# A change to a kernel

A Trainium2 kernel in raw Bass. Each change is traced through the code before it is run; then its result is given, and at the end why.

## The inputs

From the reference program:

~~~python
D_MODEL = 1024
BATCH = 1
SEQ = 512
DEPTH = 2
N_MIXERS = 2
N_LAYERS_A = (DEPTH + 1) // 2
N_LAYERS_B = DEPTH // 2
FOX_HEADS = 16
FOX_HEAD_DIM = D_MODEL // FOX_HEADS
Q_BLOCK = 128
FOX_IN = 4 * D_MODEL + FOX_HEADS
RET_HEADS = 4
RET_QK_DIM = D_MODEL // RET_HEADS
RET_V_DIM = 2 * D_MODEL // RET_HEADS
RET_CHUNK = 128
RET_IN = 2 * RET_HEADS * RET_QK_DIM + 2 * RET_HEADS * RET_V_DIM
N_GROUPS = 4
EXPERTS_PER_GROUP = 8
N_EXPERTS = N_GROUPS * EXPERTS_PER_GROUP
TOP_K = 2
EXPERT_FF = D_MODEL // 2
MOE_BLOCK = 128
EPS = 1e-6
NEG_INF = -1e30
ROPE_BASE = 10000.0
F32 = jnp.float32
GRID_W = 64
CTX_LEN = 256
ROPE_THETA = 10000.0
NORM_EPS = 1e-6
HEAD_DIM = 64
A_HEADS = 8
A_KV_HEADS = 2
A_WINDOW = 128
A_BLOCK = 128
B_HEADS = 8
B_Q_LORA = 384
B_KV_LORA = 256
B_NOPE = 64
B_ROPE = 32
B_V = 64
B_BLOCK = 128
C_HEADS = 16
C_KH = 8
C_KW = 16
A_WIDTH = A_HEADS * HEAD_DIM
A_KV_WIDTH = A_KV_HEADS * HEAD_DIM
B_WIDTH = B_HEADS * B_V
AB_MIX = A_WIDTH + B_WIDTH
def setup_inputs(seed=0):
    out = dict(first_inputs(seed))
    for name, value in second_inputs(seed + 1).items():
        if name != "x":
            out[name + "_2"] = value
    return out
def setup_inputs(seed=0):
    import zlib
    import numpy as np
    out = dict(_drawn_inputs(seed))
    spreads = {}
    factors = {'ret_gn_gain': 5.112,
     'norm_mix': 3.351,
     'router_group_b': 4.847,
     'router_expert_b': 5.041,
     'norm_final': 2.852,
     'ctx_2': 2.843,
     'ada_b_2': 7.329,
     'norm_g_2': 8.0,
     'a_sink_2': 8.0,
     'b_q_norm_g_2': 8.0,
     'b_w_uq_2': 4.763,
     'b_kv_norm_g_2': 8.0,
     'c_rpb_2': 7.887}
    for name, (base, spread) in spreads.items():
        noise = np.random.default_rng([zlib.crc32(name.encode()), seed]).standard_normal(out[name].shape)
        drawn = base * np.exp(spread * noise) if base else spread * noise
        out[name] = __import__('jax').numpy.asarray(drawn.astype(out[name].dtype))
    for name, factor in factors.items():
        out[name] = (out[name] * factor).astype(out[name].dtype)
    return out
~~~

## The kernel

This version passes the check below. Parts that the changes do not touch are left out, as marked.

~~~python
from contextlib import ExitStack
import numpy as np
import concourse.bass as bass
from concourse import mybir
F32 = mybir.dt.float32
U32 = mybir.dt.uint32
ALU = mybir.AluOpType
ACT = mybir.ActivationFunctionType
AXX = mybir.AxisListType.X
P = 128
D = 1024
KC = D // P
SEQ, CTX = 512, 256
NT, NCT = SEQ // P, CTX // P
NTA = NT + NCT
BANK = 512
EPS = 1e-6
NEG = -1e30
FOX_H, DH = 16, 64
# ... lines 20 to 66 left out
        for at, fn in ((at_cos, np.cos), (at_sin, np.sin)):
# ... lines 68 to 80 left out
    for at, name in ((V_MIX, "norm_mix"), (V_FFN, "norm_ffn"), (V_NG, "norm_g_2"), (V_C, "c_2"), (V_CC, "c_ctx_2"),
                     (V_GN, "ret_gn_gain"), (V_BQ, "b_q_norm_g_2"), (V_BKV, "b_kv_norm_g_2"), (V_END, "ada_b_2")):
# ... lines 83 to 90 left out
    at = GRID - 1 - n // 2
    wide[:, :, at:at + n] = rpb
    return np.stack([wide[:, :, GRID - 1 - q:2 * GRID - 1 - q] for q in range(GRID)], 1)
def build(nc, io):
    ctx = ExitStack()
    with ctx:
        def sb(name, shape, dt=F32):
            return ctx.enter_context(nc.sbuf_tensor(name, shape, dt))
# ... lines 99 to 103 left out
        def dram(name, shape):
            return nc.dram_tensor(name, shape, F32, kind="Internal").ap()
        H = sb("H", [P, NT, D])
# ... lines 107 to 130 left out
        psum = ctx.enter_context(nc.psum_tensor("psum", [P, 8 * BANK], F32))
# ... lines 132 to 136 left out
        def bank(i, n=BANK, p=P):
            return psum[0:p, i * BANK:i * BANK + n]
        def region(at, *shape):
            n = int(np.prod(shape))
            assert at + n <= arena_f, (at, shape)
            v = arena[:, at:at + n]
            names = "abcd"[:len(shape)]
            if len(shape) == 1:
                return v
            return v.rearrange(f"p ({' '.join(names)}) -> p {' '.join(names)}",
                               **{m: s for m, s in zip(names, shape)})
        class Count:
            def __init__(self, name):
                self.sem, self.n = sem(name), 0
            def on(self, ins):
                self.n += 1
                ins.then_inc(self.sem, 1)
# ... lines 154 to 163 left out
            def add(cls, *pieces):
                u = len(cls.units)
                cls.units.append(pieces)
                cls.per[u % RING] += 16 * len(pieces)
                cls.value.append(cls.per[u % RING])
                return u
# ... lines 170 to 185 left out
        class Stage:
# ... lines 187 to 192 left out
            def inline(self):
                timeline.remove(self)
                return self
            def s(self, name):
                return sem(f"{self.kind or self.tag}_{name}")
            def at(self, name):
                return sum(x.totals().get(name, 0) for x in self.earlier)
            def till(self, name, k):
                return self.s(name), self.at(name) + k
            def pe(self, pe): pass
# ... lines 203 to 205 left out
            def sp(self, sp): pass
        class Start(Stage):
            ZERO = rt[:, 0:8, :].rearrange("p a b -> p (a b)")
            def act(self, act):
                act.dma_start(cols[:, 0:V_END], io["vectors"][:, 0:V_END]).then_inc(self.s("vec"), 16)
                act.dma_start(adab[:, :], io["vectors"][:, V_END:V_END + 48]).then_inc(self.s("vec"), 16)
                act.dma_start(sinkb[:, :], io["vectors"][:, V_END + 48:V_END + 56]).then_inc(self.s("vec"), 16)
# ... lines 213 to 222 left out
            def sp(self, sp):
                for t in range(NT):
                    sp.dma_start(H[:, t, :], io["x"][0, t * P:(t + 1) * P, :]).then_inc(self.s(f"rows{t}"), 16)
                    if t == 0:
                        sp.dma_start(cst[:, :], io["consts"]).then_inc(self.s("const"), 16)
        def clear_blocks(sp):
            sp.dma_start(HC[:, :, :], io["ctx_2"][0].rearrange("(t p) d -> p t d", p=P)).then_inc(sem("start_context"), 16)
# ... lines 230 to 305 left out
            def pe(self, pe):
                pe.wait_ge(self.s("rows_a"), self.at("rows_a") + self.totals()["rows_a"])
                if self.side > 1:
                    pe.wait_ge(self.s("rows_v"), self.at("rows_v") + self.totals()["rows_v"])
                for c in range(self.chunks):
                    for t in range(self.tiles):
                        i = pe.transpose(bank(c % 8)[:, t * P:(t + 1) * P], self.scaled[:, t, c * P:(c + 1) * P], ident)
                    i.then_inc(self.s("turned"), 1)
# ... lines 314 to 333 left out
            def pe(self, pe):
                for g in range(2):
                    self.rows_there(pe, g)
                    for c in range(KC):
                        for t in range(2):
                            i = pe.transpose(bank(4 * g + c // 2)[:, c % 2 * 2 * P + t * P:c % 2 * 2 * P + (t + 1) * P],
                                             self.row(2 * g + t)[:, c * P:(c + 1) * P], ident)
                        if c % 2:
                            i.then_inc(self.s("turned"), 1)
                for g in range(2):
                    pe.wait_ge(self.s("rstd"), self.at("rstd") + g + 1)
                    pe.wait_ge(self.s("rows_a"), self.at("rows_a") + 3 + g)
                    pe.matmul(bank(2 + g, 2 * P), ones, self.DIAG[:, g, :], start=True, stop=True).then_inc(self.s("spread"), 1)
# ... lines 347 to 416 left out
        class Products(Stage):
# ... lines 418 to 426 left out
            def __init__(self, tag, width=8, on=None):
                super().__init__(tag)
                self.on = range(width) if on is None else on
                self.jobs, self.count, self.banks, self.holder, self.width = [], {"v": 0, "a": 0, "p": 0}, 0, {}, width
                self.fills = 0
            def job(self, eng, fill, take, units=(), release=(), n_banks=1, after=(), scratch=False, onto=None, needs=()):
                self.count[eng] += 1
                self.fills += 1
                if release:
                    self.weights.freed[units[0]] = (self.s("filled"), self.at("filled") + self.fills)
                if onto:
                    bs = onto["banks"]
                else:
                    bs = [self.on[(self.banks + i) % self.width] for i in range(n_banks)]
                    self.banks += n_banks
                j = dict(eng=eng, fill=fill, take=take, units=units, banks=bs, release=release,
                         k=self.count[eng], scratch=scratch, index=self.fills, needs=needs, filled=(),
                         after=[*after, *(self.holder[b] for b in bs if b in self.holder)])
                for b in bs:
                    self.holder[b] = j
                self.jobs.append(j)
                return j
            def side(self, eng, take, units=(), filled=(), needs=()):
                self.count[eng] += 1
                j = dict(eng=eng, fill=None, take=take, units=units, banks=(), k=self.count[eng], scratch=False,
# ... lines 452 to 457 stand in the diff
                for j in self.jobs[first:last]:
                    if not j["fill"]:
                        continue
                    for a in j["after"]:
# ... lines 462 to 468 stand in the diff
                    eng.wait_ge(self.s("taken_" + who), self.at("taken_" + who) + self.count[who])
            def drains(self, eng, who, first=0, last=None):
                for j in self.jobs[first:last]:
                    if j["eng"] == who:
                        if j["fill"]:
                            eng.wait_ge(self.s("filled"), self.at("filled") + j["index"])
                        else:
                            for u in j["units"]:
                                self.weights.wait(eng, u)
                        for f in j["filled"]:
                            eng.wait_ge(self.s("filled"), self.at("filled") + f["index"])
                        for n in j["needs"]:
# ... lines 481 to 487 stand in the diff
                    pool.wait_ge(self.s("taken_p"), self.at("taken_p") + self.count["p"])
            def dve(self, dve):
                self.drains(dve, "v")
            def act(self, act):
# ... lines 492 to 497 stand in the diff
                for c in range(k):
                    i = pe.matmul(ps[0][0:cols_[1] - cols_[0], 0:ntok], w[:, c, cols_[0]:cols_[1]],
                                  x[:, c, tok:tok + ntok], start=(c == 0), stop=(c == k - 1))
                return i
            return fill
        def mm_R(u, at, k, n, c0, width, x, t, weights=Weights):
            def fill(pe, ps):
                w = weights.view(u, at, k, n)
                for c in range(k):
                    i = pe.matmul(ps[0][:, 0:width], x[:, c, t * P:(t + 1) * P], w[:, c, c0:c0 + width],
                                  start=(c == 0), stop=(c == k - 1))
                return i
            return fill
        def turn(srcs):
            def fill(pe, ps):
# ... lines 513 to 516 left out
            return fill
        def copy_out(side, dst, scale=None):
            def take(eng, ps):
# ... lines 520 to 528 left out
        def act_out(dst, func):
            def take(eng, ps):
# ... lines 531 to 545 left out
        class Sevens:
# ... lines 547 to 580 left out
            def fill(self, A, B, tokens_first, onto=False):
                def fill(pe, ps):
# ... lines 583 to 589 left out
            def unit(self, u, tokens_first, out=None, scale=None, func=None, then=None, lead=False, hook=None, post=None, early=None, when=None):
# ... lines 591 to 605 left out
                def taker(s, m, plus):
                    if hook:
                        return lambda dve, ps: hook(dve, s, m, view(ps), plus)
                    def take(dve, ps):
# ... lines 610 to 615 left out
                def finish(s, m, made):
                    if post:
                        post(s, m, made)
                    if func:
                        def take(act, ps):
# ... lines 621 to 665 left out
        class OutProj(Stage):
# ... lines 667 to 680 left out
            def jobs(self):
# ... lines 682 to 686 left out
            def pe(self, pe):
                Weights.wait(pe, self.u)
                if self.ready:
                    pe.wait_ge(*self.ready)
                w = Weights.view(self.u, 0, self.k, D)
                for n, (t, half) in enumerate(self.jobs()):
                    if n >= 4:
                        pe.wait_ge(self.s("added"), self.at("added") + n - 3)
                    for c in range(self.k):
                        i = pe.matmul(bank(self.bank0 + n % 4), self.x[:, c, t * P:(t + 1) * P],
                                      w[:, c, half * BANK:(half + 1) * BANK], start=(c == 0), stop=(c == self.k - 1))
                    i.then_inc(self.s("filled"), 1)
                    if n in self.gates():
                        self.spread(pe, n)
# ... lines 701 to 709 left out
            def dve(self, dve):
# ... lines 711 to 716 left out
                for n, (t, half) in enumerate(self.jobs()):
                    self.between(dve, n)
                    dve.wait_ge(self.s("filled"), self.at("filled") + n + 1)
                    dst = self.row(t)[:, half * BANK:(half + 1) * BANK]
                    if self.layer is None:
                        dve.tensor_tensor(dst, bank(self.bank0 + n % 4), dst, ALU.add).then_inc(self.s("added"), 1)
                        continue
# ... lines 724 to 727 left out
                    g = self.gate[:, int(t >= NT), half * BANK:(half + 1) * BANK]
                    dve.tensor_tensor(self.tmp[:, n % 2, :], bank(self.bank0 + n % 4), g, ALU.mult).then_inc(self.s("added"), 1)
            def pool(self, pool):
                if self.layer is None:
                    return
                for n, (t, half) in enumerate(self.jobs()):
                    dst = self.row(t)[:, half * BANK:(half + 1) * BANK]
                    pool.wait_ge(self.s("added"), self.at("added") + n + 1)
                    pool.tensor_tensor(dst, self.tmp[:, n % 2, :], dst, ALU.add).then_inc(self.s("summed"), 1)
            def act(self, act):
                for g in self.gates():
                    act.wait_ge(self.s("spread"), self.at("spread") + g + 1)
                    act.activation(self.gate[:, g, :], psum[:, 6 * BANK:8 * BANK], ACT.Copy).then_inc(self.s("gate"), 1)
        class Attend(Stage):
            kind = "attend"
# ... lines 743 to 748 stand in the diff
                self.P = region(0, 4, 768)
                self.PT = region(3072, 2, 2, 6, P)
                self.parts, self.unit, self.first, self.pairs = [], [], [0], []
                self.more(heads, nq, window, scores, keys, v, out)
            def more(self, heads, nq, window, scores, keys, v, out):
                self.parts.append((window, scores, keys, v, out, nq))
                k = len(self.parts) - 1
                for pair in range(heads // 2):
                    self.pairs.append((k, pair, len(self.unit)))
                    for r in range(2 * nq):
                        self.unit.append((k, 2 * pair + r % 2, r // 2))
                        self.first.append(self.first[-1] + (len(keys(r // 2)) + 3) // 4)
                self.units = len(self.unit)
                self.depth = 4 if all(self.window(n)[1] <= BANK for n in range(self.units)) else 2
# ... lines 763 to 778 left out
            def steps(self):
                return range(self.units + self.LAG + 3)
            def s_at(self, n, c0, c1):
                at = n % self.depth * (4 * BANK // self.depth)
                return psum[:, at + c0:at + c1]
            def pe(self, pe):
                for n in self.steps():
                    if n < self.units:
                        if n >= self.depth:
                            pe.wait_ge(self.s("exp"), self.at("exp") + n - self.depth + 1)
                        k, h, i = self.unit[n]
                        masks = self.add(i) if self.add and self.masks_on_pe else []
                        for c0, c1, lhsT, rhs in self.parts[k][1](h, i):
                            here = [a for a in masks if c0 <= a[0] < c1]
                            ins = pe.matmul(self.s_at(n, c0, c1), lhsT, rhs, start=True, stop=True)
                            for m0, m1, mask in here:
                                ins = pe.matmul(self.s_at(n, m0, m1), ident, mask, start=False, stop=True,
                                                skip_group_check=True)
                        ins.then_inc(self.s("scored"), 1)
                    u = n - self.LAG
                    if 0 <= u < self.units:
# ... lines 800 to 805 stand in the diff
                    earlier = [g[0] for w in (u - 1, u - 2) if w >= 0 for g in self.groups(w) if g[1] == b]
                    if earlier:
                        pe.wait_ge(self.s("pt"), self.at("pt") + earlier[0] + 1)
                    for j in range(k):
                        i = pe.transpose(bank(b)[:, j * P:(j + 1) * P], self.P[:, u % 4, (k0 + j) * P:(k0 + j + 1) * P], ident)
                    i.then_inc(self.s("turned"), 1)
            def weigh(self, pe, m):
# ... lines 813 to 823 stand in the diff
                for n in self.steps():
                    u = n - self.LAG
                    if 0 <= u < self.units:
                        m = u // 2
                        if m >= 2:
# ... lines 829 to 847 left out
            def maximum(self, dve, n):
                k, h, i = self.unit[n]
                adds = self.add(i) if self.add and not self.masks_on_pe and k == 0 else []
                for c0, c1, a in adds:
                    ins = dve.tensor_tensor(self.s_at(n, c0, c1), self.s_at(n, c0, c1), a, ALU.add)
                if adds:
                    dve_step.then(dve, ins)
                ins = dve.tensor_reduce(sm[:, 0, n:n + 1], self.s_at(n, *self.window(n)), AXX, ALU.max, negate=True)
                if self.sink:
                    dve_step.then(dve, ins)
                    ins = dve.tensor_tensor(sm[:, 0, n:n + 1], sm[:, 0, n:n + 1], self.nsink[:, h:h + 1], ALU.min)
                return ins
            def dve(self, dve):
                ends = {(self.pairs + [(0, 0, self.units)])[p + 1][2]: p for p in range(len(self.pairs))}
                for n in self.steps():
# ... lines 863 to 865 left out
                    if 1 <= n <= self.units:
                        self.normalise(dve, n - 1)
                    u = n - self.LAG - 1
                    if u in ends:
                        p = ends[u]
# ... lines 871 to 877 stand in the diff
                rs = sm[:, 1, n:n + 1]
                if self.sink:
                    dve_step.then(dve, dve.tensor_tensor(rs, rs, sm[:, 3, n:n + 1], ALU.add))
                dve_step.then(dve, dve.reciprocal(sm[:, 2, n:n + 1], rs))
                p = self.P[:, n % 4, 0:hi - lo]
                dve.tensor_scalar(p, p, sm[:, 2, n:n + 1], None, ALU.mult).then_inc(self.s("norm"), 1)
        class Sinks(Attend):
# ... lines 885 to 899 left out
        def seven_proj(tag, halves, w, layer):
            p = Products(tag)
            us = [Weights.add((0, KC, BANK, w[:, BANK * b:BANK * (b + 1)])) for b in range(2)]
# ... lines 903 to 911 left out
            def spread_gate():
                for half in range(2):
                    def fill(pe, ps, half=half):
# ... lines 915 to 938 left out
                def add(s, m, made, b=b):
                    if b and s != m:
                        return
                    dst = place_of(b, s, m)
                    added[b, s, m] = p.side("p", lambda pool, ps: pool.tensor_tensor(dst, TMP[:, 2 * s + m], dst, ALU.add), needs=[made])
# ... lines 944 to 947 left out
        class LastProj(OutProj):
            Y, G, JUNK = region(4096, NT, D), region(8192, D), region(9216, D)
            def act(self, act):
                act.dma_start(self.G, io["final_g_2"].partition_broadcast(P)).then_inc(sem("last_gain"), 16)
                super().act(act)
                for t in range(NT):
# ... lines 954 to 956 left out
                    act.activation(self.JUNK, H[:, t, :], ACT.Square, accum_out=st[:, 0, t:t + 1]).then_inc(sem("last_squared"), 1)
            def sp(self, sp):
                Weights.load(sp, self.unit)
                for t in range(NT):
                    sp.wait_ge(sem("last_made"), t + 1)
                    sp.dma_start(io["out"][0, t * P:(t + 1) * P, :], self.Y[:, t, :]).then_inc(sem("last_stored"), 16)
                sp.wait_ge(sem("last_stored"), 16 * NT)
            def made(self, dve, t):
# ... lines 965 to 968 left out
                dve.scalar_tensor_tensor(self.Y[:, t, :], H[:, t, :], r, self.G, ALU.mult, ALU.mult).then_inc(sem("last_made"), 1)
# ... lines 970 to 986 left out
        class RouteProj(OutProj):
# ... lines 988 to 1041 left out
            def pe(self, pe):
                if self.ready:
                    pe.wait_ge(*self.ready)
                Weights.wait(pe, self.u)
# ... lines 1046 to 1086 left out
            def act(self, act):
# ... lines 1088 to 1091 left out
                def take(t, halves):
# ... lines 1093 to 1097 left out
                def scale(g):
                    act.wait_ge(*self.n("rstd", g + 1))
                    act.wait_ge(*self.n("squared", 2 * g + 2))
                    for t in range(2 * g, 2 * g + 2):
                        act.activation(self.rows[:, t, :], H[:, t, :], ACT.Copy, scale=st[:, 3, t:t + 1]).then_inc(self.r("rowed"), 1)
# ... lines 1103 to 1121 left out
            A = rt[:, 2:4, :].rearrange("p k (t e) -> p k t e", t=NT)
# ... lines 1123 to 1189 left out
            def place(self, dve, g):
# ... lines 1191 to 1214 left out
                def add(n):
                    t, half = self.jobs()[n]
                    dst = H[:, t, half * BANK:(half + 1) * BANK]
                    dve.wait_ge(self.s("filled"), self.at("filled") + n + 1)
                    dve.tensor_tensor(dst, bank(self.bank0 + n % 4), dst, ALU.add).then_inc(self.s("added"), 1)
# ... lines 1220 to 1320 left out
            def add(cls, *pieces):
                u = len(cls.units)
                cls.units.append(pieces)
                cls.per[u % 2] += 16 * len(pieces)
                cls.value.append(cls.per[u % 2])
                return u
# ... lines 1327 to 1416 left out
        class ContextMixing(ContextLane):
            W0 = ContextLane.W0
            ZT, QA = region(W0, KC, CTX), region(W0 + 2048, 4, CTX)
            KA, VA = region(W0 + 3072, CTX), region(W0 + 3328, NCT, P)
            CQT, CKVT, VB = region(W0 + 3584, 3, CTX), region(W0 + 4352, 2, CTX), region(W0 + 4864, NCT, 256)
            PX, PTX = region(W0 + 5376, 2, NCT, CTX), region(W0 + 6400, 2, NCT, CTX)
            KR = region(W0 + 7424, CTX)
            CQ, CKV = (region(W0 + 7680, Q_LORA), region(W0 + 4352, Q_LORA)), region(W0 + 4864, NCT, KV_LORA)
            ROWS, JUNK = region(W0 + 2048, NCT, D), region(W0 + 4096, D)
# ... lines 1426 to 1429 left out
            def jobs(self):
# ... lines 1431 to 1442 left out
                for n in range(4):
                    def take(act, ps, n=n):
# ... lines 1445 to 1449 left out
                    p.job("a", mm_T(uq[n // 2], 0, KC, 256, (n % 2 * P, n % 2 * P + P), X, 0, CTX, CW), take, units=(uq[n // 2],),
                          release=(1,) if n % 2 else ())
                p.job("v", mm_T(ukv, 0, KC, 256, (0, P), X, 0, CTX, CW), copy_out("v", self.KA), units=(ukv,))
                for t in range(NCT):
                    p.job("v", mm_R(ukv, 0, KC, 256, P, P, X, t, CW), copy_out("v", self.VA[:, t, :]), units=(ukv,),
                          release=(1,) if t else ())
# ... lines 1456 to 1459 left out
                for t in range(NCT):
                    p.job("v", mm_R(ucq, 0, KC, 256, 0, 256, X, t, CW), copy_out("v", self.CQ[t][:, 0:256]), units=(ucq,),
                          release=(1,) if t else ())
# ... lines 1463 to 1471 left out
                for t in range(NCT):
                    p.job("v", mm_R(uc, 0, KC, 256, 0, 256, X, t, CW), copy_out("v", self.CKV[:, t, :]), units=(uc,),
                          release=(1,) if t else ())
# ... lines 1475 to 1552 left out
            def steps(self, e, part):
                if 11 <= e < 21:
                    return [(e - 11, 0, 8)] if part else []
                if 24 <= e < 27:
                    return [(8 + 2 * (e - 24) + part, 8, 12)]
                if 28 <= e < 31:
                    return [(12 + 2 * (e - 28) + part, 12, 16)]
                return []
            def attend_pe(self, pe, n, h0, h1):
                if n < h1:
# ... lines 1563 to 1567 left out
                    ins.then_inc(self.heads.s("scored"), 1)
# ... lines 1569 to 1666 left out
            def act(self, act, e, part):
                if part:
# ... lines 1669 to 1672 left out
                    self.first.drains(act, "a", *in_share(e, 5, 11, 11))
                    self.latent.drains(act, "a", *in_share(e, 11, 21, 11))
# ... lines 1675 to 1682 left out
                    if e == 23:
                        self.rotary(act)
                        self.second[0].drains(act, "a")
                    if e == 27:
# ... lines 1687 to 1689 left out
                        self.second[1].drains(act, "a")
# ... lines 1691 to 1694 left out
            def dve(self, dve, e, part):
                if part:
# ... lines 1697 to 1700 left out
                    self.first.drains(dve, "v", *in_share(e, 5, 11, 11))
                    self.latent.drains(dve, "v", *in_share(e, 11, 21, 11))
# ... lines 1703 to 1706 left out
                    if e == 23:
                        self.second[0].drains(dve, "v")
                    if e == 27:
                        dve.wait_ge(self.s("kept"), 16 * 4)
                        self.second[1].drains(dve, "v")
# ... lines 1712 to 1719 left out
        class ContextValues(ContextLane):
            W0 = ContextLane.W0
            ZT, GATE, DIAG = region(W0, KC, CTX), region(W0 + 2048, D), region(W0 + 3072, KC, P)
            TMP, ROWS, JUNK = region(W0 + 4096, 2, 256), region(W0 + 4608, NCT, D), region(W0 + 6656, D)
            KC_, VC = region(W0 + 2048, KC, CTX), region(W0, NCT, D)
            def jobs(self):
# ... lines 1726 to 1735 left out
                for q in range(4):
                    u = CW.add((0, KC, 256, wo[:, 256 * q:256 * (q + 1)]))
                    for t in range(NCT):
                        def take(dve, ps, q=q, t=t):
# ... lines 1740 to 1758 left out
            def pe(self, pe, e, part):
                if not part:
                    return
                if e == 5:
                    pe.wait_ge(self.s("fetched"), 16)
                self.out.pe(pe, *in_share(e, 5, 13, 10))
                if e == 14:
                    self.out.all_taken(pe)
                    self.norm_pe(pe, self.ROWS)
                if e == 15:
                    self.normed(pe)
                self.last.pe(pe, *in_share(e, 15, 27, 16))
            def act(self, act, e, part):
# ... lines 1772 to 1775 left out
                self.out.drains(act, "a", *in_share(e, 5, 13, 10))
# ... lines 1777 to 1781 left out
                self.last.drains(act, "a", *in_share(e, 15, 27, 16))
                if e == 16:
                    act.wait_ge(*self.norm.till("rows_a", 1))
                    act.dma_start(HC[:, 0, :], io["norm_final"].partition_broadcast(P)).then_inc(sem("second_gain"), 16)
# ... lines 1786 to 1789 left out
            def dve(self, dve, e, part):
# ... lines 1791 to 1798 left out
                self.out.drains(dve, "v", *in_share(e, 5, 13, 10))
# ... lines 1800 to 1803 left out
                self.last.drains(dve, "v", *in_share(e, 15, 27, 16))
# ... lines 1805 to 1809 left out
        class Experts(Stage):
# ... lines 1811 to 1842 left out
            def s(self, name):
                return sem(f"{self.tag if name[:2] == 'x_' else self.kind}_{name}")
# ... lines 1845 to 1863 left out
            def sp(self, sp):
                for v in (0, 1, 3, 4, 5, 6, 2, 7, *range(self.SLOTS, 3 * NE)):
                    e, what = divmod(v, 3)
                    if v < RING:
                        sp.wait_ge(*Weights.freed[self.base + v - RING])
# ... lines 1869 to 2012 left out
            def lay_late(self, dve):
                dve.wait_ge(self.s("late_turned"), self.at("late_turned") + 1)
                dve.tensor_copy(self.XG[1], psum[:, 2 * BANK:4 * BANK]).then_inc(self.s("late_laid"), 1)
# ... lines 2016 to 2108 left out
            def pool(self, pool):
# ... lines 2110 to 2119 left out
                with pool.If(n > 0):
# ... lines 2121 to 2129 left out
                    for n, (t, k) in enumerate((t, k) for t in range(NT) for k in range(2)):
# ... lines 2131 to 2137 left out
                        pool.tensor_tensor(H[:, t, :], row, H[:, t, :], ALU.add).then_inc(self.s("x_done"), 1)
                        pool.wait_ge(self.s("x_done"), 2 * n + 3)
        class CombineNorm(RawNorm):
            JUNK = region(3 * NT * D, D)
# ... lines 2142 to 2149 left out
            def act(self, act):
                for t in range(NT):
# ... lines 2152 to 2154 left out
                    act.activation(self.JUNK, H[:, t, :], ACT.Square, accum_out=st[:, 0, t:t + 1]).then_inc(self.s("squares"), 1)
# ... lines 2156 to 2164 left out
        class CombineNorms(RawNorm):
            Z = region(2 * NT * D, NT, D)
            G, JUNK = HC[:, 0, :], region(13312, D)
# ... lines 2168 to 2190 left out
            def dve(self, dve):
                dve.wait_ge(sem("second_gain"), 16)
                for t in range(NT):
                    dve.wait_ge(*self.experts.summed(t + 1))
                    dve.tensor_tensor(self.Z[:, t, :], H[:, t, :], self.G, ALU.mult).then_inc(self.s("rows_v"), 1)
# ... lines 2196 to 2205 left out
            def scale_rows(self, pool):
                pool.wait_ge(sem("first_root"), 1)
                for t in range(NT):
                    pool.tensor_scalar(H[:, t, :], self.Z[:, t, :], s2[:, 1, t:t + 1], None, ALU.mult).then_inc(sem("first_root"), 1)
                pool.wait_ge(sem("first_root"), NT + 1)
        class FoxProducts(Products):
# ... lines 2212 to 2217 left out
            def sp(self, sp):
                for u in self.us:
                    Weights.load(sp, u)
                if not self.half:
                    clear_blocks(sp)
# ... lines 2223 to 2236 left out
            def dve(self, dve):
                if not self.half:
                    self.drains(dve, "v", 0, self.lead)
# ... lines 2240 to 2247 left out
                self.drains(dve, "v", self.lead)
            def act(self, act):
                if not self.half:
                    tmp = self.tmp[0:FOX_H]
                    self.drains(act, "a", 0, self.lead)
# ... lines 2253 to 2256 left out
                self.drains(act, "a", self.lead)
        def use_units(stage, *us):
            def sp(eng):
                for u in us:
                    Weights.load(eng, u)
            stage.sp = sp
# ... lines 2263 to 2270 left out
        class FetchingProducts(Products):
            pairs = ()
            norms = None
            def pool(self, pool):
# ... lines 2275 to 2277 left out
                pool.wait_ge(done["act"], place(self.tag))
# ... lines 2279 to 2288 left out
        def modulation(p, unit, layer, q):
            x = M_ROWS[:, q % 2, :]
            def fill(pe, ps):
# ... lines 2292 to 2298 left out
            def take(dve, ps):
# ... lines 2300 to 2307 left out
            return lambda: p.job("v", turn([x]), take, after=[rows])
        def fox():
            QT, KT = region(12288, 8, SEQ), region(16384, 8, SEQ)
            V, GT = region(20480, NT, 512), region(22528, 4, SEQ)
# ... lines 2312 to 2314 left out
            norm.slack = {(e, other): 1 for e in ("pe", "act", "dve", "pool") for other in done}
            w = io["fox_w_in"][0]
            def small(pool):
                pool.dma_start(wr[:, :, 0:FOX_H], w[:, 4 * D:4 * D + FOX_H].rearrange("(c p) g -> p c g", p=P)).then_inc(sem("forget_w"), 16)
                pool.dma_start(bf[0:FOX_H], io["fox_b_f"][0].unsqueeze(1)).then_inc(sem("forget_w"), 16)
                pool.wait_ge(sem("forget_w"), 32)
# ... lines 2321 to 2327 stand in the diff
                    us.append(Weights.add((0, KC, 512, w[:, D * i + 512 * g:D * i + 512 * (g + 1)])))
                    if i < 3:
                        ms.append(Weights.add((0, KC, 512, io["ada_w_2"][0][:, 512 * (3 * g + i):512 * (3 * g + i + 1)])))
                p.us = [u for pair in zip(us, ms) for u in pair] + us[3:]
                if not g:
                    p.behind(norm)
                sevens.begin(p).weight_sums(us[0], tokens=True, eng="v")
                def forget(p=p):
                    def fill(pe, ps):
# ... lines 2337 to 2340 left out
                    p.job("v", fill, lambda eng, ps: eng.tensor_scalar(z[0:FOX_H], ps[0][0:FOX_H, :], bf[0:FOX_H], None, ALU.add))
                    p.lead = len(p.jobs)
                for i, (dst, scale) in enumerate(((QT, DH ** -0.5), (KT, None))):
                    def out(s, m, dst=dst):
                        return [(dst[0:64, 4 * m + hh:4 * m + hh + 3:2, 256 * s:256 * (s + 1)], lambda x, hh=hh: x[64 * hh:64 * (hh + 1)])
                                for hh in range(2)]
                    sevens.unit(us[i], False, out, scale=scale, then=lambda u=us[i + 1]: sevens.weight_sums(u), lead=(i == 0),
                                early=forget if i == g == 0 else None)
                    if i:
                        turned()
                    turned = modulation(p, ms[i], 0, 3 * g + i)
                sevens.unit(us[2], True, whole(V), then=lambda: sevens.weight_sums(us[3]))
                turned()
                turned = modulation(p, ms[2], 0, 3 * g + 2)
# ... lines 2355 to 2367 stand in the diff
            tag = ("n0", "fa1", "fa1", "fa1", None)[i]
            return tag and place(tag)
        def free_in_retention(i):
            return place("rn3")
        def moe(layer, after):
            route = next(stage for stage in timeline if stage.tag == ("fo1", "ro3")[layer])
            lane = ContextValues("late", 1) if layer else ContextMixing("early", 0)
            experts = Experts(f"ex{layer}", layer, after, route, lane.inline())
# ... lines 2376 to 2380 left out
        R_BN, R_MV = region(24000, NT, 6), region(24064, NT, 2)
        class Retain(Stage):
# ... lines 2383 to 2385 left out
            def __init__(self, tag, h, inner, lead, first):
                super().__init__(tag)
                self.h, self.inner, self.lead, self.first = h, inner, lead, first
            def sp(self, sp):
                self.inner.sp(sp)
            def pe(self, pe):
                for j in range(NT):
                    for c in range(2):
                        i = pe.matmul(bank(j, SEQ - j * P), R_K[:, c, j * P:(j + 1) * P], R_Q[:, c, j * P:SEQ],
                                      start=(c == 0), stop=(c == 1))
                    i.then_inc(self.s("scored"), 1)
                for i in range(NT):
                    pe.wait_ge(self.s("decayed"), self.at("decayed") + i + 1)
                    for j in range(i + 1):
                        m = pe.matmul(bank(4 + i), R_ST[:, j, (i - j) * P:(i - j + 1) * P], R_V[:, j, :],
                                      start=(j == 0), stop=(j == i))
                    m.then_inc(self.s("weighed"), 1)
                self.inner.pe(pe, 0, self.first)
                pe.wait_ge(self.s("gated"), self.at("gated") + NT)
                for c in range(4):
                    for i in range(NT):
                        m = pe.transpose(bank(4 + c)[:, i * P:(i + 1) * P], R_Y[:, i, c * P:(c + 1) * P], ident)
                    m.then_inc(self.s("turned"), 1)
                self.inner.pe(pe, self.first)
            def dve(self, dve):
# ... lines 2411 to 2414 left out
                self.inner.drains(dve, "v", 0, self.lead)
                for i in range(NT):
                    dve.wait_ge(self.s("weighed"), self.at("weighed") + i + 1)
                    dve_step.then(dve, dve.bn_stats(R_BN[:, i, :], bank(4 + i)))
                    ins = dve.bn_aggr(R_MV[:, i, :], R_BN[:, i, :])
# ... lines 2420 to 2425 left out
                self.inner.drains(dve, "v", self.lead, self.first)
# ... lines 2427 to 2429 left out
                self.inner.drains(dve, "v", self.first)
            def laid(self):
                return self.s("laid"), self.at("laid") + 2
            def take(self, eng, c):
# ... lines 2434 to 2442 left out
            def act(self, act):
                roots(self, act, NT)
                self.inner.drains(act, "a", 0, self.first)
# ... lines 2446 to 2448 left out
                self.inner.drains(act, "a", self.first)
        def retention():
# ... lines 2451 to 2472 left out
            for h in range(RET_H):
# ... lines 2474 to 2503 left out
                inner = Products(f"rq{h}", width=4).inline()
# ... lines 2505 to 2532 left out
        def tok_T(p, us, at, k, n, cs, x, dst, take_of, eng, ctx_too=True, release=False):
            p.job(eng, mm_T(us, at, k, n, cs, x, 0, SEQ), take_of(dst[:, 0:SEQ]), units=(us,),
                  release=(1,) if release and not ctx_too else ())
            if ctx_too:
                p.job(eng, mm_T(us, at, k, n, cs, x, SEQ, CTX), take_of(dst[:, SEQ:SEQ + CTX]), units=(us,),
                      release=(1,) if release else ())
        ZT_A, ZT_B = region(9216, 4, SEQ), region(24000, 4, SEQ)
        def mixer_a():
            QT, KT = region(12288, 8, SEQ), region(18432, 2, SEQ)
            V, ZT = region(19968, NTA, P), ZT_A
# ... lines 2543 to 2577 left out
            for t in range(NT):
                def later(t=t):
                    def take(eng, ps):
# ... lines 2581 to 2589 left out
            for t in range(NT):
# ... lines 2591 to 2593 left out
                def take(dve, ps, t=t, kr=kr, cos=cos, sin=sin):
# ... lines 2595 to 2599 left out
                def later(t=t, kr=kr, made=made):
                    def take(act, ps):
# ... lines 2602 to 2623 left out
        class LoraNorms(Stage):
# ... lines 2625 to 2631 left out
            def target(self, i):
                k, c = self.places()[i]
                rows, dst, at, width = self.sides[k]
                return bank(i), dst[:, c, 0:SEQ], cols[:, at + c:at + c + 1]
            def act(self, act):
                for i, (k, t) in enumerate(self.items):
                    rows, dst, at, width = self.sides[k]
                    self.p.taken(act, self.p.latents[k][t])
                    ins = act.activation(self.JUNK[:, 0:width], rows[:, t, :], ACT.Square, accum_out=s2[:, 0, i:i + 1])
                    act_step.then(act, ins)
                    if t == NT - 1:
                        ins = act.nop()
                        ins.then_inc(self.s("squares"), 1)
# ... lines 2645 to 2649 left out
            JUNK = region(8704, 512)
            def dve(self, dve):
                for k in range(2):
                    rows, dst, at, width = self.sides[k]
# ... lines 2654 to 2666 left out
            def pe(self, pe):
                self.p.all_taken(pe)
                for i, (k, c) in enumerate(self.places()):
                    pe.wait_ge(self.s("scaled"), NT * (k + 1))
                    src, dst, gain = self.target(i)
                    rows = self.sides[k][0]
                    for t in range(NT):
                        ins = pe.transpose(src[:, t * P:(t + 1) * P], rows[:, t, c * P:(c + 1) * P], ident)
                    ins.then_inc(self.s("turned"), 1)
        class LoraProducts(Products):
            norms, latents, rest = None, None, 0
            def pe(self, pe):
                super().pe(pe)
                self.norms.pe(pe)
            def act(self, act):
                self.drains(act, "a", 0, self.rest)
                self.norms.act(act)
                self.drains(act, "a", self.rest)
                self.norms.out_act(act)
            def dve(self, dve):
                self.drains(dve, "v", 0, self.rest)
                self.norms.dve(dve)
                self.drains(dve, "v", self.rest)
                self.norms.out_dve(dve)
        def mixer_b():
            cqT, ckvT, KR = region(12288, 3, NTA * P), region(14592, 2, NTA * P), region(16128, NTA, B_ROPE)
            QT, KT = region(16320, 4, NTA * P), region(19392, 4, NTA * P)
            V = region(22464, NTA, 256)
# ... lines 2695 to 2705 left out
            for t in range(NT):
                s = "va"[t % 2]
                latents[0].append(p.job(s, mm_R(u1, 0, KC, 384, 0, 384, XT, t), copy_out(s, CQ[:, t, :]), units=(u1,),
                                        release=(1,) if t == NT - 1 else ()))
# ... lines 2710 to 2712 left out
            for t in range(NT):
                def take(dve, ps, t=t):
# ... lines 2715 to 2720 left out
                latents[1].append(p.job("v", mm_R(u2, 0, KC, 288, 0, 288, XT, t), take, units=(u2,),
                                        release=(1,) if t == NT - 1 else (), scratch=True))
# ... lines 2723 to 2728 left out
            for g in range(2):
# ... lines 2730 to 2739 left out
                for t in range(NT):
# ... lines 2741 to 2754 left out
                    for which, fill, take, buf, dst, sc in (
# ... lines 2756 to 2759 left out
                        def later(t=t, buf=buf, dst=dst, sc=sc, made=made):
                            def take(eng, ps):
# ... lines 2762 to 2773 left out
        class Neighbours(Attend):
# ... lines 2775 to 2790 left out
            def pool(self, pool):
                for pair in range(1, self.heads // 2 - 1):
                    pool.wait_ge(self.s("max"), self.at("max") + 2 * NT * pair)
# ... lines 2794 to 2809 left out
        def mixer_c():
            w = io["c_in_w_2"][0]
            sevens = Sevens([region(18432 + 1024 * a, 4, 256) for a in range(4)], region(0, 4, 256), region(1024, 4, 256))
            for g in range(2):
                QT, KT = region(6144, 2, 4, SEQ), region(10240, 8, NTA // 2 * P)
                V, ZT = region(13312, NTA, 512), region(16384, 4, SEQ)
# ... lines 2816 to 2818 left out
                us = [Weights.add((0, KC, 512, w[:, D * i + 512 * g:D * i + 512 * (g + 1)])) for i in range(4)]
# ... lines 2820 to 2889 left out
def kernel(**inputs):
# ... lines 2891 to 2896 left out
    io = {k[3:]: nc.dram_tensor(k, a.shape, mybir.dt.from_np(a.dtype), kind="ExternalInput").ap() for k, a in arrays.items()}
    io["out"] = nc.dram_tensor("out", (1, SEQ, D), F32, kind="ExternalOutput").ap()
# ... lines 2899 to 2901 left out
~~~

## The check

Each version is built for the chip and then run in the instruction-level simulator with its race detector on. The run must end, and the outputs must be finite and agree with the reference within bounds. A version can fail by a data race, a semaphore race, a deadlock, NaN or inf, wrong values, a read of memory that it has not written, or a refusal by the build. The simulator fills memory that was never written with NaN and refuses most reads of bytes that still belong to an earlier tile.

## Change 1, to the kernel above

~~~diff
--- before.py
+++ after.py
@@ -452,6 +452,8 @@
                          needs=needs, filled=filled, after=())
                 self.jobs.append(j)
                 return j
+            def place(self, b):
+                return bank(b)
             def taken(self, eng, j):
                 eng.wait_ge(self.s("taken_" + j["eng"]), self.at("taken_" + j["eng"]) + j["k"])
             def pe(self, pe, first=0, last=None):
@@ -462,7 +464,7 @@
                         self.taken(pe, a)
                     for u in j["units"]:
                         self.weights.wait(pe, u)
-                    i = j["fill"](pe, [bank(b) for b in j["banks"]])
+                    i = j["fill"](pe, [self.place(b) for b in j["banks"]])
                     i.then_inc(self.s("filled"), 1)
             def all_taken(self, eng):
                 for who in "va":
@@ -481,7 +483,7 @@
                             self.taken(eng, n)
                         if j["scratch"] and j["k"] > 1:
                             eng.wait_ge(self.s("taken_" + who), self.at("taken_" + who) + j["k"] - 1)
-                        j["take"](eng, [bank(b) for b in j["banks"]]).then_inc(self.s("taken_" + who), 1)
+                        j["take"](eng, [self.place(b) for b in j["banks"]]).then_inc(self.s("taken_" + who), 1)
             def pool_sums(self, pool):
                 if self.count["p"]:
                     self.drains(pool, "p")
@@ -492,6 +494,9 @@
                 self.drains(act, "a")
             def pool(self, pool):
                 self.drains(pool, "p")
+        class HalfBankProducts(Products):
+            def place(self, b):
+                return psum[:, 256 * b:256 * (b + 1)]
         def mm_T(u, at, k, n, cols_, x, tok, ntok, weights=Weights):
             def fill(pe, ps):
                 w = weights.view(u, at, k, n)
@@ -743,6 +748,16 @@
             LAG = 3
             table = 0
             nsink = rt[:, 11, 0:8]
+            OUT = 6, 7
+            inner = None
+            def share(self, n):
+                k, m = len(self.inner.jobs), len(self.steps())
+                return k * max(n, 0) // m, k * (max(n, -1) + 1) // m
+            def sp(self, sp):
+                if self.inner:
+                    self.inner.sp(sp)
+            def out_at(self, pair):
+                return self.OUT[pair % len(self.OUT)] * BANK
             def __init__(self, tag, heads, nq, window, scores, keys, v, out, add=None, sink=False, masks_on_pe=False):
                 super().__init__(tag)
                 self.heads, self.add, self.sink, self.masks_on_pe = heads, add, sink, masks_on_pe
@@ -800,6 +815,8 @@
                         self.turn(pe, u)
                     if u >= 2 and u % 2 == 0 and u <= self.units:
                         self.weigh(pe, u // 2 - 1)
+                    if self.inner:
+                        self.inner.pe(pe, *self.share(n))
             def turn(self, pe, u):
                 pe.wait_ge(self.s("norm"), self.at("norm") + u + 1)
                 for item, b, k0, k in self.groups(u):
@@ -813,11 +830,12 @@
                 k, h, i = self.unit[2 * m]
                 keys, pair, v = self.keys(2 * m), self.pair_of(2 * m), self.parts[k][3]
                 pe.wait_ge(self.s("pt"), self.at("pt") + self.first[2 * m + 2])
-                if i == 0 and pair >= 2:
-                    pe.wait_ge(self.s("out"), self.at("out") + pair - 1)
+                if i == 0 and pair >= len(self.OUT):
+                    pe.wait_ge(self.s("out"), self.at("out") + pair + 1 - len(self.OUT))
+                at = self.out_at(pair) + i * P
                 for n, kt in enumerate(keys):
                     for hh in range(2):
-                        ins = pe.matmul(psum[hh * DH:(hh + 1) * DH, (6 + pair % 2) * BANK + i * P:(6 + pair % 2) * BANK + (i + 1) * P],
+                        ins = pe.matmul(psum[hh * DH:(hh + 1) * DH, at:at + P],
                                         v(h + hh, kt), self.PT[:, m % 2, hh, n, :], start=(n == 0), stop=(n == len(keys) - 1))
                 ins.then_inc(self.s("weighed"), 1)
             def act(self, act):
@@ -871,7 +889,12 @@
                         k, pair, at = self.pairs[p]
                         out, nq = self.parts[k][4](pair), self.parts[k][5]
                         dve.wait_ge(self.s("weighed"), self.at("weighed") + u // 2)
-                        dve.tensor_tensor(out, bank(6 + p % 2)[:, 0:nq * P], out, ALU.mult).then_inc(self.s("out"), 1)
+                        o = psum[:, self.out_at(p):self.out_at(p) + nq * P]
+                        dve.tensor_tensor(out, o, out, ALU.mult).then_inc(self.s("out"), 1)
+                    if self.inner and n:
+                        self.inner.drains(dve, "v", *self.share(n - 1))
+                if self.inner:
+                    self.inner.drains(dve, "v", self.share(n)[0])
             def normalise(self, dve, n):
                 lo, hi = self.window(n)
                 dve.wait_ge(self.s("exp"), self.at("exp") + n + 1)
@@ -2321,7 +2344,9 @@
             norm.pool = small
             quads = [region(1024 * a, 4, 256) for a in range(6)]
             sevens = Sevens(quads[0:4], quads[4], quads[5])
+            first_gate, GT1 = region(10240, 4, SEQ), GT
             for g in range(2):
+                GT = GT1 if g else first_gate
                 p = FoxProducts(f"fox{g}", g, z, c, nc_, tmp, QT, KT)
                 us, ms = [], []
                 for i in range(4):
@@ -2355,13 +2380,23 @@
                 sevens.unit(us[3], False, turned_whole(GT), func=ACT.Sigmoid)
                 turned()
                 causal = cst[:, C_CAUSAL:C_CAUSAL + P]
-                Attend(f"fa{g}", 8, NT, lambda i: (0, (i + 1) * P),
+                a = Attend(f"fa{g}", 8, NT, lambda i: (0, (i + 1) * P),
                        lambda h, i: [(0, (i + 1) * P, QT[0:66, h, i * P:(i + 1) * P], KT[0:66, h, 0:(i + 1) * P])],
                        lambda i: range(i + 1),
-                       lambda h, kt: V[:, kt, h * DH:(h + 1) * DH], lambda q: GT[:, q, :],
+                       lambda h, kt: V[:, kt, h * DH:(h + 1) * DH], lambda q, GT=GT: GT[:, q, :],
                        add=lambda i: [(i * P, (i + 1) * P, causal)], masks_on_pe=True)
-                u = Weights.add((0, 4, D, io["fox_w_out"][0][512 * g:512 * (g + 1), :]))
-                use_units(RouteProj("fo1", 0, u, 4, GT) if g else OutProj("fo0", u, 4, GT, NT), u)
+                if not g:
+                    continue
+                us = [Weights.add((0, 4, D, io["fox_w_out"][0][512 * k:512 * (k + 1), :])) for k in range(2)]
+                a.OUT = 6,
+                a.inner = HalfBankProducts("fo0", width=4, on=(10, 14, 11, 15)).inline()
+                for n in range(4 * NT):
+                    t, at = n // 4, slice(256 * (n % 4), 256 * (n % 4 + 1))
+                    a.inner.job("v", mm_R(us[0], 0, 4, D, at.start, 256, first_gate, t),
+                                lambda dve, ps, t=t, at=at: dve.tensor_tensor(H[:, t, at], ps[0], H[:, t, at], ALU.add),
+                                units=(us[0],), release=(1,) if n == 4 * NT - 1 else ())
+                use_units(a.inner, us[0])
+                use_units(RouteProj("fo1", 0, us[1], 4, GT), us[1])
         def place(tag):
             return next(k for k, stage in enumerate(timeline) if stage.tag == tag)
         def free_in_fox(i):
~~~

### Trace

1. The diff, hunk by hunk.
 - `Products.place(b)` returns `bank(b)`; `pe` and `drains` call it.
 - `HalfBankProducts.place` gives `psum[:, 256*b:256*(b+1)]`.
 - `Attend` gains `OUT = 6, 7`, `inner`, `share`, `sp` and `out_at`.
 - `Attend.pe` runs `self.inner.pe(pe, *self.share(n))` at the end of each step.
 - `weigh` takes its bank from `out_at` and waits for `out` at `pair + 1 - len(self.OUT)`.
 - `Attend.dve` reads `out_at(p)`, drains inner jobs one step late, and drains the rest after the loop.
 - `fox` gives group 0 its own gate at `region(10240, 4, SEQ)`.
 - The first output projection becomes 16 inner jobs inside `fa1`, on half banks 10, 14, 11, 15, with `a.OUT = 6,`. The stage `fo0` leaves the timeline.

2. Names and shapes. `mm_R` writes `ps[0][:, 0:256]`, exactly a half bank. Half 15 ends at 4096 = 8·512, in bounds. The weight view is `[P, 4, D]` with columns `256*(n%4)`, and x is `first_gate` with `[c, t*P]`: a valid product with K=128. The DVE take has one PSUM input and one SBUF input, which is legal. The lambdas bind `t`, `at` and `GT` by default arguments. Closed.

3. Gate lifetime. `fox0` writes `first_gate` (10240–12288), `fa0` multiplies into it through `GT=GT`, and `fa1` reads it. It ends where `QT` begins (12288) and lies above the quads (end 6144) and Attend's P and PT (end 6144). No printed fox line collides.

4. Weights ring. `fox1` units come first, then `us[0]` and `us[1]`; `sp` loads them in that order, through `fa1.sp` and then the RouteProj. The last inner job sets `freed[us[0]]`. The total number of units is unchanged. Closed.

5. Share arithmetic. Units = 8·4 = 32, and steps = 32+3+3 = 38. Job k falls at the first n with 16(n+1)//38 ≥ k+1: steps 2, 4, 7, 9, 11, 14, 16, 18, 21, 23, 26, 28, 30, 33, 35, 37. DVE drains a job in its step n+1. Step 37 drains `share(36)` = (15, 15), and the tail drains from `share(37)[0]` = 15. All 16 jobs are taken, each once.

6. Does the single output bank deadlock? `weigh` for pair p, i = 0 runs at PE step 8p+5 and waits for out ≥ p. DVE produces that at step 8p+4, after weighed ≥ 4p, which PE issues at step 8p+3. DVE drains before that need only fills of earlier PE steps. No cycle exists.

7. Physical banks of the inner jobs. 256·10 = 2560 is bank 5, first half; 11 is bank 5, second half; 14 and 15 are the halves of bank 7. Jobs go 5, 7, 5, 7. `holder` is keyed by half-bank number, so job k waits only for job k−4, and job k−2 shares its bank without a recorded dependency. The Trainium skill's PSUM page says that a PE write and a VectorE read in one bank and quadrant collide even at disjoint columns.

8. Is job k−2's take ordered some other way? In the middle, job 2 is at PE step 7. `turn` for u=4 waited for norm ≥ 5, that is `normalise(4)`, in DVE step 5. Job 0 was drained in DVE step 3, earlier on the same queue. The engine queue is FIFO and the wait is on a later completion, so this pair is covered. Job 8 (step 21) waits for norm ≥ 19, DVE step 19; job 6 (step 16) was drained at step 17. Covered.

9. The last trips. Job 14 is at step 35; the last norm wait was 32, DVE step 32, and job 12 was drained at step 31. Covered. Job 15 is at step 37 in bank 7; job 13 was filled at step 33 and drained in DVE step 34. After step 34 PE makes no norm wait, because u ≥ 32. Remaining printed waits are pt ≥ `first[32]` in `weigh(15)`, taken_v for job 10 (from job 14), taken_v for job 11, and `self.weights.wait` for `us[0]`. None of these semaphore names or values includes the take of job 13, unless a left-out DVE line increments pt that late. Job 15's matmul into bank 7 is therefore unordered with DVE's read of job 13 in bank 7, as the printed lines stand.

10. Do the transposes also use bank 5? Scores have depth 4 (windows up to 512), filling banks 0–3; outputs had 6 and 7, which leaves 4 and 5 for the transposes. `groups` is left out. `earlier` searches u−1 and u−2 for a group in the same bank, which is what alternation of items over two banks needs; a bank by position in the unit would also fit the text. The diff moves the outputs off 7 but touches no transpose bank.

11. If items alternate, each fox unit has one group, so odd units turn in bank 5. Job 2 is filled in half 11 at PE step 7. PE step 8 turns u=5, writing up to `k*P` columns of bank 5 after norm ≥ 6 (DVE step 6) and the earlier pt. DVE reads job 2 only in step 8, after `normalise(7)`. Nothing makes PE wait for that take. Conversely, an inner matmul after an odd unit's turn in the same step has no wait for the pt copy. Both would be accesses without order.

12. Zero regions. An inner `start=True` clears bits of the whole bank, but the other half's group is finished, and clearing keeps data. Closed for values.

13. Stage after. RouteProj uses banks from 4; whatever orders it behind `fa1` is the stage mechanism, on left-out lines. DVE finishes all inner takes inside `fa1`.

14. Weighing. The gate, the ring, the share bounds and the output wait close. The half-bank scheme tracks halves while the hardware hazard is by bank. Step 9 leaves one pair in bank 7 without an ordering wait, and step 11 probably adds many in bank 5. The likely result is a data race, with some doubt because `groups` is unseen and the step 9 pair touches disjoint bytes.

Verdict before the run: it fails with a data race (chance of passing: 36 in 100).

### Result

The version failed with a data race.

~~~text
PsumBankConflict: PSUM bank conflict (core 0): PE WRITE(psum) and the earlier DVE READ(psum) both use PSUM bank 7, partitions 0-31, and nothing orders them: the earlier instruction is DVE instruction #353 and engine PE is only synchronized with DVE instructions through #352.
Prior Instruction I-17543 : DVE TensorTensor wait:S[products_filled]>=83 out=[dt.float32@H_set+3328:[[4096, 128], [1, 256]]] in=[dt.float32@psum_set+3584:[[4096, 128], [1, 256]], dt.float32@H_set+3328:[[4096, 128], [1, 256]]] op=AluOpType.add  update:S[products_taken_v]++1
Current Instruction I-3211 :  PE Matmult wait:S[w_ready2]>=80 out=[dt.float32@psum_set+3840:[[4096, 128], [1, 256]]] in=[dt.float32@ring_set+8960:[[12288, 128], [1, 256]], dt.float32@arena_set+10624:[[26624, 128], [1, 128]]] start_tensor_calc=True stop_tensor_calc=False tile_size=(128, 128) tile_position=(0, 0) 
~~~

## Trying a fix

Step 9 found this pair: the write at `psum_set+3840` is job 15 in half 15, the read at `psum_set+3584` job 13's take, #353, one past PE's #352. Each job needs the take of the job two before; the `job` call can name it.

~~~diff
--- before.py
+++ after.py
@@ -2395,5 +2395,5 @@
                     a.inner.job("v", mm_R(us[0], 0, 4, D, at.start, 256, first_gate, t),
                                 lambda dve, ps, t=t, at=at: dve.tensor_tensor(H[:, t, at], ps[0], H[:, t, at], ALU.add),
-                                units=(us[0],), release=(1,) if n == 4 * NT - 1 else ())
+                                units=(us[0],), release=(1,) if n == 4 * NT - 1 else (), after=a.inner.jobs[-2:-1])
                 use_units(a.inner, us[0])
                 use_units(RouteProj("fo1", 0, us[1], 4, GT), us[1])
~~~

The slice is empty for jobs 0 and 1 and holds job k−2 afterwards, so PE waits for its take before writing that bank's other half. Job 13 is drained in DVE step 34, which needs nothing from PE step 37, and earlier pairs are spaced likewise: no deadlock. Transposes in bank 5 likely stay clear, since the run reached job 15. The left-out ordering into `RouteProj`, which likely reuses bank 7, is the remaining risk. Chance of passing: 83 in 100.

The patched version passed the check.

The run confirms the missing order: with the wait for job k−2, the conflict in bank 7 is gone. It was not run on a chip. The patch cures the fault; for jobs 2 to 14 the norm waits already gave that order. The wait for job k−4 becomes redundant, since the take of job k−2 comes later on the same queue; filling one half while DVE reads the other was the fault itself. Keying `holder` by `b // 2` in `HalfBankProducts` was another place.

## Why change 1 failed

A PSUM hazard between two engines goes by bank and quadrant, not by columns: the message shows it, and the Trainium skill's PSUM page says that a TensorE write and a VectorE read there collide even at disjoint columns. If they overlap on a chip, that gives error 1004, and the read mostly returns wrong data. Before the change, `OutProj` gave each job in flight a whole bank, and `added` ≥ n − 3 protected its reuse.

The trace in hindsight. Step 9 decided it, and its numbers (fills at steps 33 and 37, take in DVE step 34, last norm wait 32) recount correctly. Steps 7 and 8 hold too: earlier pairs are covered by norm waits, such as job 6's take at DVE step 17 before norm 19.

Step 14 is false in "step 11 probably adds many in bank 5": the patched version keeps bank 5 for the even jobs, at the same steps, beside the same transposes, and the check finds no conflict. Step 11's condition, that items alternate, was a guess resting on the left-out `groups`. Step 13 also rested on left-out lines. Its "banks from 4" has no printed support: `bank0` is not shown, and the `4` in the `RouteProj` call fits `k`, the 4 in the unit `(0, 4, D, ...)`. The pass settles the order behind `fa1` as far as the simulator goes, not which banks are used.

To carry over. When a change splits PSUM banks into halves that are tracked as separate slots, check that each access by one engine is ordered with every access by another engine to either half of the same bank and quadrant, especially in the final trips, where waits from the surrounding loop run out.
